# A change to a kernel

A Trainium2 kernel in raw Bass. Each change is traced through the code before it is run; then its result is given, and at the end why.

## The inputs

From the reference program:

~~~python
D_MODEL = 1024
BATCH = 1
SEQ = 256
DEPTH = 2
CHUNK = 64
Q_BLOCK = 128
NORM_EPS = 1e-6
RWKV_HEADS = 8
RWKV_HEAD_DIM = 64
RWKV_WIDTH = RWKV_HEADS * RWKV_HEAD_DIM
DECAY_LORA = 64
ICLR_LORA = 64
GATE_LORA = 128
DECAY_SCALE = math.exp(-0.5)
LNX_EPS = 64e-5
MLA_HEADS = 8
Q_LORA = 384
KV_LORA = 256
QK_NOPE = 64
QK_ROPE = 32
V_HEAD = 64
ROPE_THETA = 10000.0
D_FF = 2816
N_EXPERTS = 8
TOP_K = 2
D_FF_EXPERT = 3584
N_DENSE = (DEPTH + 1) // 2
N_MOE = DEPTH // 2
SHIFT_SIZES = (RWKV_WIDTH, RWKV_WIDTH, RWKV_WIDTH, DECAY_LORA, ICLR_LORA, GATE_LORA)
REST_SIZES = (Q_LORA, KV_LORA, QK_ROPE, D_MODEL, D_MODEL)
SHIFT_WIDTH = sum(SHIFT_SIZES)
IN_WIDTH = SHIFT_WIDTH + sum(REST_SIZES)
HEAD_DIM = 64
A_HEADS = 8
IDX_HEADS = 4
IDX_DIM = 64
TOPK_MAX = 256
B_HEADS = 4
B_VDIM = 2 * HEAD_DIM
D_A = A_HEADS * HEAD_DIM
D_B = B_HEADS * B_VDIM
FFN_HIDDEN = -(-8 * D_MODEL // (3 * 256)) * 256
EPS = 1e-6
DENSE_Q_BLOCK = 128
SPARSE_Q_BLOCK = 32
POS_OFFSET_MAX = 4096
def setup_inputs(seed=0):
    out = dict(first_inputs(seed))
    for name, value in second_inputs(seed + 1).items():
        if name != "x":
            out[name + "_2"] = value
    return out
def setup_inputs(seed=0):
    import zlib
    import numpy as np
    out = dict(_drawn_inputs(seed))
    spreads = {}
    factors = {'a0': 3.275,
     'k_k': 4.222,
     'lnx_g': 3.534,
     'lnx_b': 4.752,
     'q_norm': 7.506,
     'kv_norm': 3.501,
     'router_b': 3.096,
     'a_q_norm_2': 8.0,
     'a_k_norm_2': 8.0,
     'idx_k_norm_2': 3.684,
     'b_q_norm_2': 4.416,
     'b_k_norm_2': 4.991,
     'b_subln_2': 3.488}
    for name, (base, spread) in spreads.items():
        noise = np.random.default_rng([zlib.crc32(name.encode()), seed]).standard_normal(out[name].shape)
        drawn = base * np.exp(spread * noise) if base else spread * noise
        out[name] = __import__('jax').numpy.asarray(drawn.astype(out[name].dtype))
    for name, factor in factors.items():
        out[name] = (out[name] * factor).astype(out[name].dtype)
    return out
~~~

## The kernel

This version passes the check below. Parts that the changes do not touch are left out, as marked.

~~~python
import math
from contextlib import ExitStack
import numpy as np
import concourse.bass as bass
import concourse.mybir as mybir
F32 = mybir.dt.float32
I32 = mybir.dt.int32
ALU = mybir.AluOpType
ACT = mybir.ActivationFunctionType
AX = mybir.AxisListType
P = 128
T = 256
TT = T // P
D = 1024
KD = D // P
# ... lines 16 to 26 left out
EXPERTS = 8
FW = 256
SLOTS = 6
NB = 4
MLA_SCALE = 96 ** -0.5
HEAD_SCALE = 64 ** -0.5
# ... lines 33 to 47 stand in the diff
ROUND = 1.5 * 2 ** 23
CONST = {}
# ... lines 50 to 56 stand in the diff
V1 = {}
_at = 0
for _n, _w in [("ada_b0", 24), ("ada_b1", 24), ("norm_mix", 8), ("norm_ffn", 8), ("tshift_mu", 14), ("w0", 4),
# ... lines 60 to 84 left out
def constants():
    k = np.zeros((P, NCONST), np.float32)
    def put(name, a, rows=slice(0, P)):
        at, w = CONST[name]
        k[rows, at:at + w] = a
# ... lines 90 to 113 left out
    f = np.zeros((P, 2), np.float32)
    f32, f64 = np.float32(10000) ** (-np.arange(0, 32, 2, dtype=np.float32) / np.float32(32)), \
        np.float32(1) / np.float32(10000) ** (np.arange(0, 64, 2, dtype=np.float32) / np.float32(64))
    f[64:96, 0] = np.tile(f32, 2)
    f[:, 1] = np.tile(f64, 4)
    put("freq", f)
    put("eps", np.array([EPS, LNX_EPS, 1e-12], np.float32)[None, :])
# ... lines 121 to 127 stand in the diff
    def __init__(self, n):
        self.n, self.pos, self.done, self.per = n, 0, [0] * n, 0
    def next(self):
        b = self.pos % self.n
        self.pos += 1
# ... lines 133 to 136 left out
        self.pos = -(-self.pos // self.n) * self.n
        self.before, self.per = list(self.done), per
# ... lines 139 to 142 left out
def build(nc, A, out):
    ctx = ExitStack()
    with ctx:
        def sb(name, shape, dt=F32):
            return ctx.enter_context(nc.sbuf_tensor(name, shape, dt))
# ... lines 148 to 156 left out
        w4 = sb("w4", [P, 20 * 1024])
        sh = sb("sh", [P, SHIFT_M, T])
        qa = sb("qa", [P, 6, T])
        sg = sb("sg", [P, 16, T])
        state = sb("state", [P, RJ, 64])
        xrhs = sb("xrhs", [P, 512])
        mod = sb("mod", [P, 24])
        mod_next = sb("mod_next", [P, 24])
        gain = sb("gain", [P, 8])
        cpad = sb("cpad", [P, KD, 43])
        small = sb("small", [P, 128])
        pc = sb("pc", [P, RJ, NCH])
# ... lines 169 to 175 stand in the diff
        ring_loaded = [sem(f"ring_loaded{i}") for i in range(SLOTS)]
        ring_used = [sem(f"ring_used{i}") for i in range(SLOTS)]
        filled = [sem(f"filled{i}") for i in range(NB + 4)]
        drained = [sem(f"drained{i}") for i in range(NB + 4)]
        dve_step, act_step = sem("dve_step"), sem("act_step")
        silu_ready = sem("silu_ready")
        acc_full = sem("acc_full")
        angles = sem("angles")
        selected, ids_ready, grouped, weighted = sem("selected"), sem("ids_ready"), sem("grouped"), sem("weighted")
        cw_copied = sem("cw_copied")
        y_full, y_drained = sem("y_full"), sem("y_drained")
# ... lines 187 to 225 left out
        sent, heard, used_banks = {}, {}, {}
        def one(name):
            sent[name] = sent.get(name, 0) + 1
            return 1
# ... lines 230 to 236 left out
            def read_out(key):
                b, k, per = used_banks[key]
                return drained[b], count(k + 1, per)
            def full(key):
                b, k, per = used_banks[key]
                return filled[b], count(k + 1, per)
            def stepped():
                steps[0] += 1
                return steps[0]
            return reg, count, next_of, read_out, full, stepped
        def psum_of(key):
            return area[used_banks[key][0]]
        def reader_of(key):
            return drained[used_banks[key][0]]
# ... lines 251 to 257 left out
        def c(name, lo=0, hi=None):
            a, w = CONST[name]
            return con[:, a + lo:a + (w if hi is None else hi)]
        def over(ap, n):
            return ap.unsqueeze(1).to_broadcast([ap.shape[0], n, ap.shape[-1]])
        ident, blk = c("ident"), c("blk")
# ... lines 264 to 305 left out
        sil = tiles(1, 4)
        hgT = W4[:, 0:KD * NJ * P].rearrange("p (k s) -> p k s", k=KD)
        y_at = KD * NJ * P
# ... lines 309 to 329 stand in the diff
        rl = W4[:, 12 * 1024:12 * 1024 + 1536].rearrange("p (h n) -> p h n", h=4)
        sc, wk, gt, eq = (W4[:, 14 * 1024 + i * 384:14 * 1024 + (i + 1) * 384] for i in range(4))
        selm = W4[:, 14 * 1024 + 1536:14 * 1024 + 1920]
# ... lines 333 to 335 left out
        oA2, oB2 = tiles(18, 4), tiles(19, 4)
        mrg2, tmp2 = tiles(12, 8), tiles(14, 4)
# ... lines 338 to 345 stand in the diff
            if tag[0] == "A":
                return sm2, pb2, pT2, oA2, selm, HEAD_SCALE, 8, 1
# ... lines 348 to 350 left out
        def _(pe):
            reg, count, next_of, read_out, full, stepped = counts_of("pe")
            banks, beside, slots = Turns(NB), ([3], [0] * 4), Turns(SLOTS)
            release = []
            def mm(o, lhsT, rhs, start=True, stop=True, last=False, skip=False):
                ins = nc.tensor.matmul(o, lhsT, rhs, start=start, stop=stop, skip_group_check=skip)
                if release and not last:
                    ins.then_inc(ring_used[release.pop(0)], 1)
                return ins
            def take(key):
                b, k, per = used_banks[key] = banks.next()
                if k or per:
                    pe.wait_ge(drained[b], count(k, per))
                return bank[b], filled[b]
            def take_beside(key, among=range(4)):
                at, used = beside
# ... lines 367 to 375 left out
            def piece(kc, n=None):
                s, k, per = slots.next()
                n = n or 2048 // kc
                pe.wait_ge(ring_loaded[s], count(k + 1, per) * 16)
                return s, (lambda k0, lo, hi: ring[:, s, k0 * n + lo:k0 * n + hi])
# ... lines 381 to 384 left out
            def sumsq(tag, groups, src=sq, take=take):
                pe.wait_ge(squared, next_of("squared"))
                for g, js in enumerate(groups):
                    t, f = take(tag + (g,))
                    contract(t[:, 0:T], len(js), lambda k: ones[:, :], lambda k: src[:, js[k], :]).then_inc(f, 1)
# ... lines 390 to 409 left out
            def attention(tag, q_of, k_of, v_of, rows, take_scores):
# ... lines 411 to 418 left out
                for hd in range(n):
# ... lines 420 to 431 left out
                    mm(t[rows(hd), P:T], v_of(hd, 1), pT[:, hd % 2, T:T + P], False, True, last=True,
                       skip=True).then_inc(f, 1)
            def norm_sums(tag, take=take):
                place = []
                def pair(p):
# ... lines 437 to 448 left out
            def project(tag, kt, src, pair=None):
                n = 2048 // kt
                for q in range(D // n):
                    s, w = piece(kt)
                    for m in range(n // P):
                        at = q * (n // P) + m
# ... lines 455 to 496 left out
            def ffn(key, pair):
                n = FF // FW
                for i in range(n):
                    ffn_up(key + (i,), i == 0)
                    for b in range(0 if i else 4):
                        mm(accum[:, 2 * b:2 * b + 2, :].rearrange("p m t -> p (m t)"), zeros, con[:, 0:512],
                           True, False, skip=True)
# ... lines 504 to 571 stand in the diff
                for a in range(TT):
                    for g in range(2):
                        t, f = take(("hnat", a, g))
                        for i in range(4):
                            ins = nc.tensor.transpose(t[:, i * P:(i + 1) * P], h[:, g * 4 + i, a * P:(a + 1) * P], ident)
# ... lines 577 to 583 left out
                mm(t[:, 16:24], ones[:, :], router["sel"](1), False, True, last=True).then_inc(f, 1)
                pe.wait_ge(*read_out(("hnat", 1, 1)))
                pe.wait_ge(grouped, next_of("grouped"))
                for lo, hi in GATHER:
                    for k in range(KD):
                        t, f = take(("gather", lo, k))
# ... lines 590 to 596 stand in the diff
                            ins = mm(t[:, n * T + a * P:n * T + (a + 1) * P],
                                     router[name](a)[:, r:r + 1].to_broadcast([P, P]), ident, last=True)
                    ins.then_inc(f, 1)
# ... lines 600 to 618 stand in the diff
                        ins.then_inc(acc_full, one("acc_full"))
                    if m in (3, 5, 7):
# ... lines 621 to 625 left out
            nc.tensor.transpose(t[:, 0:KD], c_rows, ident[0:KD, 0:KD]).then_inc(f, 1)
# ... lines 627 to 639 left out
            first = norm_sums(("n1", 0))
# ... lines 641 to 646 left out
            for v in range(3):
                t, f = take(("vec", v))
                nc.tensor.transpose(t[:, 0:P], vrow[:, v, :], ident).then_inc(f, 1)
            mod_columns(0, 0)
            for l in range(2):
                rest_at, mods_at, held = [0], [0], [None]
                def rest_tile():
# ... lines 654 to 659 left out
                    lo, M, at = tile
# ... lines 661 to 871 left out
            first = norm_sums(("m1", 0))
# ... lines 873 to 984 left out
        def _(act):
            reg, count, next_of, read_out, full, stepped = counts_of("act")
            def fn(o, i, f, **kw):
                return nc.scalar.activation(o, i, f, **kw)
# ... lines 989 to 992 left out
            def root(keys, buf, n, eps=0):
                at = 0
# ... lines 995 to 1064 left out
            for l in range(2):
# ... lines 1066 to 1179 left out
                fn(ysq[:, :, :], yT[:, :, :], ACT.Square).then_inc(squared, one("squared"))
# ... lines 1181 to 1203 left out
                else:
# ... lines 1205 to 1208 left out
                    for a in range(TT):
                        for g in range(2):
                            act.wait_ge(*full(("hnat", a, g)))
                            fn(h_nat[:, a, g * 512:(g + 1) * 512], psum_of(("hnat", a, g))[:, 0:512], ACT.Copy
                               ).then_inc(reader_of(("hnat", a, g)), 1)
                    for lo, hi in GATHER:
                        for k in range(0, KD, 2):
# ... lines 1216 to 1233 stand in the diff
            nc.scalar.activation(small[:, 4:8], psum_of(("lam",))[:, 0:4], ACT.Exp
                                 ).then_inc(reader_of(("lam",)), 1)
            x_squares()
            for l in range(2):
                root([(("m1", l, 0), 1)], rs, D)
                def head_squares(i):
                    g, n = HN_GROUPS[i]
                    fn(sq2[:, 0:n, :], qk[:, g:g + n, :], ACT.Square).then_inc(squared, one("squared"))
# ... lines 1242 to 1336 left out
        def _(dve):
            reg, count, next_of, read_out, full, stepped = counts_of("dve")
            gates = Turns(1)
            V = nc.vector
            def tt(o, a, b, op):
                return V.tensor_tensor(o, a, b, op)
            def ts(o, a, s1, s2=None, op0=ALU.mult, op1=ALU.add):
                return V.tensor_scalar(o, a, s1, s2, op0, op1) if s2 is not None else V.tensor_scalar(o, a, s1, None, op0)
            def stt(o, a, s, b, op0, op1):
                return V.scalar_tensor_tensor(out=o, in0=a, scalar=s, in1=b, op0=op0, op1=op1)
            MUL, ADD, SUB = ALU.mult, ALU.add, ALU.subtract
# ... lines 1348 to 1373 left out
            def attention(tag, lam=None):
# ... lines 1375 to 1385 left out
                def normed(u):
# ... lines 1387 to 1392 left out
                    if comps == 2 and u % 2:
# ... lines 1394 to 1397 left out
                        stt(p0[:, P:3 * P], p[:, P:3 * P], r[:, 1:2], p0[:, P:3 * P], MUL, ADD).then_inc(probs, one("probs"))
# ... lines 1399 to 1411 left out
            def pick(s, m, k, gt_, eq_, cum_, st):
                ts(gt_, s, m, op0=ALU.is_gt).then_inc(dve_step, 1)
                dve.wait_ge(dve_step, stepped())
                ts(eq_, s, m, op0=ALU.is_equal).then_inc(dve_step, 1)
                dve.wait_ge(dve_step, stepped())
                V.tensor_reduce(small[:, st:st + 1], gt_, AX.X, ADD).then_inc(dve_step, 1)
                dve.wait_ge(dve_step, stepped())
                ts(small[:, st:st + 1], small[:, st:st + 1], -1.0, float(k)).then_inc(dve_step, 1)
                dve.wait_ge(dve_step, stepped())
                n = s.shape[-1]
                V.tensor_tensor_scan(cum_, c("reset")[:, 1:2].to_broadcast([P, n]), eq_, 0.0, MUL, ADD).then_inc(dve_step, 1)
                dve.wait_ge(dve_step, stepped())
                ts(cum_, cum_, small[:, st:st + 1], op0=ALU.is_le).then_inc(dve_step, 1)
# ... lines 1425 to 1429 left out
            def gated_hidden(key, n):
                for i in range(n):
                    for m in range(2):
# ... lines 1433 to 1435 left out
                        _, k, per = gates.next()
                        dve.wait_ge(silu_ready, count(k + 1, per))
# ... lines 1438 to 1454 stand in the diff
                dve.wait_ge(selected, sent["selected"])
                dve.wait_ge(*full(("pos",)))
# ... lines 1457 to 1477 stand in the diff
                            ins = ts(pick_in[:, a, j * P + lo:j * P + hi], c("iota", at, at + hi - lo),
                                     router["posr"](a)[:, r:r + 1], op0=ALU.is_equal)
                ins.then_inc(grouped, one("grouped"))
                dve.wait_ge(router_exp, next_of("router_exp"))
                for a in range(TT):
                    tt(router["e"](a), router["e"](a), router["sel"](a), MUL).then_inc(dve_step, 1)
                    dve.wait_ge(dve_step, stepped())
                    V.tensor_reduce(small[:, 29:30], router["e"](a), AX.X, ADD).then_inc(dve_step, 1)
                    dve.wait_ge(dve_step, stepped())
                    V.reciprocal(small[:, 29:30], small[:, 29:30]).then_inc(dve_step, 1)
# ... lines 1488 to 1508 stand in the diff
            V.memset(vrow[:, :, :], 0.0).then_inc(vectors_zeroed, one("vectors_zeroed"))
            def rotary_angles():
                dve.wait_ge(consts_in, next_of("consts_in", 16))
                dve.wait_ge(pos_in, next_of("pos_in", 32))
                V.tensor_copy(pos_f[:, 0:2, :], pos_i[:, :, :]).then_inc(dve_step, 1)
                dve.wait_ge(dve_step, stepped())
                for b in range(2):
                    for k, (add_turn, add_angle) in enumerate(((0.25, math.pi / 2), (0.0, 0.0))):
                        o = turn[:, 2 * b + k, :]
                        n_ = turns[:, 0, :]
                        ts(o, pos_f[:, b, :], c("freq")[:, b:b + 1]).then_inc(dve_step, 1)
                        dve.wait_ge(dve_step, stepped())
                        ts(n_, o, 1.0 / TWO_PI, add_turn).then_inc(dve_step, 1)
                        dve.wait_ge(dve_step, stepped())
                        ts(n_, n_, ROUND, op0=ADD).then_inc(dve_step, 1)
                        dve.wait_ge(dve_step, stepped())
                        ts(n_, n_, -ROUND, op0=ADD).then_inc(dve_step, 1)
                        dve.wait_ge(dve_step, stepped())
                        stt(o, n_, -TWO_PI_HI, o, MUL, ADD).then_inc(dve_step, 1)
                        dve.wait_ge(dve_step, stepped())
                        stt(o, n_, -(TWO_PI - TWO_PI_HI), o, MUL, ADD).then_inc(dve_step, 1)
                        dve.wait_ge(dve_step, stepped())
                        ts(o, o, add_angle, op0=ADD).then_inc(dve_step, 1)
                        dve.wait_ge(dve_step, stepped())
                        ts(o, o, 3.1415925, -3.1415925, ALU.min, ALU.max).then_inc(dve_step, 1)
                        dve.wait_ge(dve_step, stepped())
                ts(small[:, 126:127], turn[:, 0, 0:1], 1.0).then_inc(angles, one("angles"))
            for k in range(0, KD, 2):
                dve.wait_ge(*full(("xT", k)))
                t = psum_of(("xT", k))
                V.tensor_copy(x[:, k:k + 2, :], t[:, 0:512].rearrange("p (j t) -> p j t", t=T)).then_inc(reader_of(("xT", k)), 1)
            dve.wait_ge(*read_out(("xT", 6)))
            for l in range(2):
                if l == 0:
                    rotary_angles()
                    for v in range(3):
                        dve.wait_ge(*full(("vec", v)))
                        t = psum_of(("vec", v))
                        V.tensor_copy(pv[:, v, :], t[:, 0:P]).then_inc(reader_of(("vec", v)), 1)
# ... lines 1548 to 1716 left out
                tt(kpe[pe_rows, 1, :], qa[pe_rows, 5, :], rope[pe_rows, 0, :], MUL).then_inc(dve_step, 1)
# ... lines 1718 to 1721 left out
                V.tensor_copy(krot[pe_rows, :, :], kpe[pe_rows, 0:1, :].to_broadcast([32, 8, T])).then_inc(roped, one("roped"))
                for m in range(KD):
                    dve.wait_ge(*full(("ya", l, m)))
                    t = psum_of(("ya", l, m))
                    tt(mrg1[:, m, :], t[:, 0:T], sg[:, m, :], MUL).then_inc(reader_of(("ya", l, m)), 1)
# ... lines 1727 to 1729 left out
                for m in range(KD):
                    dve.wait_ge(*full(("yb", l, m)))
                    t = psum_of(("yb", l, m))
                    tt(tmp1[:, m % 4, :], t[:, 0:T], sg[:, 8 + m, :], MUL).then_inc(reader_of(("yb", l, m)), 1)
# ... lines 1734 to 1736 left out
                for m in range(KD):
                    dve.wait_ge(*full(("wo", l, m)))
                    t = psum_of(("wo", l, m))
                    stt(x[:, m, :], t[:, 0:T], mod[:, 16 + m:17 + m], x[:, m, :], MUL, ADD).then_inc(reader_of(("wo", l, m)), 1)
# ... lines 1741 to 1745 left out
                else:
                    for a in range(TT):
                        dve.wait_ge(*full(("logits", a)))
                        t = psum_of(("logits", a))
                        V.tensor_copy(router["lg"](a), t[:, 0:8]).then_inc(reader_of(("logits", a)), 1)
                        dve.wait_ge(*read_out(("logits", a)))
                        V.max(router["m8"](a), router["lg"](a)).then_inc(dve_step, 1)
                        dve.wait_ge(dve_step, stepped())
                        ins = ts(small[:, 24 + a:25 + a], router["m8"](a)[:, 0:1], -1.0)
                        if a == 0:
                            ins.then_inc(dve_step, 1)
# ... lines 1757 to 1772 stand in the diff
                    ins = stt(x[:, m, :], accum[:, m, :], mod[:, 16 + m:17 + m], x[:, m, :], MUL, ADD)
                    if m % 2:
                        ins.then_inc(x_ready, one("x_ready"))
                dve.wait_ge(x_ready, sent["x_ready"])
# ... lines 1777 to 1783 left out
            for l in range(2):
                tt(small[:, 8 + l:9 + l], small[:, 5 + 2 * l:6 + 2 * l], small[:, 4 + 2 * l:5 + 2 * l], SUB).then_inc(dve_step, 1)
                dve.wait_ge(dve_step, stepped())
                ts(small[:, 8 + l:9 + l], small[:, 8 + l:9 + l], -LAM_INIT[l], op0=ADD).then_inc(dve_step, 1)
                dve.wait_ge(dve_step, stepped())
            dve.wait_ge(x_ready, sent["x_ready"])
            for l in range(2):
                full_norm(("m1", l, 0), h, col2(l, "attn_norm", 0, 8), h_ready, "h_ready")
                for g, n in HN_GROUPS:
# ... lines 1793 to 1799 left out
                    dve.wait_ge(headscaled, sent["headscaled"])
# ... lines 1801 to 1876 left out
        def _(sp_):
            reg, count, next_of, read_out, full, stepped = counts_of("sp")
            slots = Turns(SLOTS)
            def load(src, kc, n):
                s, k, per = slots.next()
                if k or per:
                    sp_.wait_ge(ring_used[s], k + reg[0] * per if per else k)
                sp_.dma_start(ring[:, s, 0:kc * n].rearrange("p (c n) -> p c n", c=kc), src).then_inc(ring_loaded[s], 16)
            def rows(w):
# ... lines 1886 to 1904 left out
            for l in range(2):
# ... lines 1906 to 1910 left out
                for what in FILL_ALL:
                    if what == "R":
                        if tile % 2 == 0:
                            at, n, _ = B1_REST[tile // 2]
# ... lines 1915 to 1927 left out
                    ffn(A["ffn_w1"][0], A["ffn_w3"][0], A["ffn_w2"][0])
                else:
# ... lines 1930 to 1945 stand in the diff
            for l in range(2):
                for at, n, kind in B2_PIECES:
                    load(rows(A["w_in_2"][l])[:, :, at:at + n], 8, n)
# ... lines 1949 to 1954 left out
        def _(pool):
            def vector_in(v, row, src, n=P, col=0):
                r = src.shape[0] if len(src.shape) == 2 else 1
                pool.dma_start(vrow[row:row + r, v, col:col + n],
                               src if len(src.shape) == 2 else src.unsqueeze(0)).then_inc(vectors_in, 16)
# ... lines 1960 to 1976 left out
            for l in range(2):
                if l:
                    b, k, _ = used_banks["g", 0, 3]
# ... lines 1980 to 2001 left out
    arrays, A = {}, {}
# ... lines 2003 to 2005 left out
        A[name] = nc.dram_tensor(f"in_{name}_dram", a.shape, _mybir.dt.from_np(a.dtype), kind="ExternalInput").ap()
# ... lines 2007 to 2010 left out
~~~

## The check

Each version is built for the chip and then run in the instruction-level simulator with its race detector on. The run must end, and the outputs must be finite and agree with the reference within bounds. A version can fail by a data race, a semaphore race, a deadlock, NaN or inf, wrong values, a read of memory that it has not written, or a refusal by the build. The simulator fills memory that was never written with NaN and refuses most reads of bytes that still belong to an earlier tile.

## Change 1, to the kernel above

~~~diff
--- before.py
+++ after.py
@@ -33,15 +33,30 @@
 K_SEL = 64
 NEG = -1.0e30
 GONE = -3.0e38
-JOBS = [[(0, 128, 0, 0)], [(0, 128, 0, 128)], [(0, 128, 1, 0)], [(0, 128, 1, 128)],
-        [(0, 128, 2, 0)], [(0, 64, 2, 128), (64, 128, 7, 0)],
-        [(0, 128, 3, 0)], [(0, 128, 4, 0)], [(0, 128, 5, 0)], [(0, 128, 6, 0)]]
-GROUPS = [([0], [0, 1]), ([1], [2, 3]), ([2, 7], [4, 5]), ([3], [6]), ([4], [7]), ([5], [8]), ([6], [9])]
-PAIRS = GROUPS[0:2]
+PLACES = [256, 192, 128, 128, 128, 96, 96, 32, 32]
+JOBS = [[(0, 128, 0, 0)], [(0, 128, 0, 128)], [(0, 96, 5, 0), (96, 128, 7, 0)],
+        [(0, 128, 1, 0)], [(0, 64, 1, 128), (64, 128, 1, 128)], [(0, 96, 6, 0), (96, 128, 8, 0)],
+        [(0, 128, 2, 0)], [(0, 128, 3, 0)], [(0, 128, 4, 0)]]
+HALVED = 4
+GROUPS = [([0, 1], [2]), ([3, 4], [5]), ([], [6]), ([], [7]), ([], [8])]
 NJ = len(JOBS)
+ROW_AT = [0, 128, -96, 64]
 CHUNKS_E = FF_E // FW
 UNITS = [(g, i) for g in range(len(GROUPS)) for i in range(CHUNKS_E)]
 GATHER = [(0, 512), (512, 1024), (1024, NJ * P)]
+NP = len(PLACES)
+def columns_of(j):
+    return [(lo + a, min(lo + b, hi), r) for lo, hi, r, _ in JOBS[j] for a, b in ((0, 64), (64, 96)) if lo + a < hi] \
+        if len(JOBS[j]) > 1 else [(0, P, JOBS[j][0][2])]
+def places_of(j):
+    return sorted({r for _, _, r, _ in JOBS[j]})
+def up_pieces(g):
+    pair, singles = GROUPS[g]
+    order = [(w, JOBS[pair[0]][0][2]) for w in ("moe_w1", "moe_w3")] if pair else []
+    return order + [(w, r) for j in singles for w in ("moe_w1", "moe_w3") for r in places_of(j)]
+def down_pieces(g):
+    pair, singles = GROUPS[g]
+    return ([JOBS[pair[0]][0][2]] if pair else []) + [r for j in singles for r in places_of(j)]
 UNSEL = 1024.0
 TWO_PI = 2 * math.pi
 TWO_PI_HI = 6.28125
@@ -50,7 +65,7 @@
 _at = 0
 for _n, _w in [("ident", P), ("blk", P), ("strict", P), ("incl", P), ("lvl0t", P), ("lvl", 6 * P),
                ("rot64", P), ("rot96", 96), ("mla", 384), ("causal", 384), ("reset", T), ("freq", 2),
-               ("tri", P), ("iota", T), ("iota_p", 3), ("index", EXPERTS), ("pick_q", 12), ("eps", 3)]:
+               ("tri", P), ("iota", T), ("iota_p", 4), ("index", EXPERTS), ("pick_q", 12), ("eps", 3)]:
     CONST[_n] = (_at, _w)
     _at += _w
 NCONST = _at
@@ -121,7 +136,7 @@
     put("pick_q", i % 32 == np.arange(12)[None, :])
     put("tri", i < j)
     put("iota", np.arange(T)[None, :] + 0 * i)
-    put("iota_p", np.concatenate([i, i + P, np.where(i < 64, i + P, i - 64)], 1))
+    put("iota_p", np.concatenate([i + n for n in ROW_AT], 1))
     put("index", np.arange(EXPERTS)[None, :] + 0 * i)
     return k
 class Turns:
@@ -169,7 +184,7 @@
         iwt = sb("iwt", [P, TT, 4])
         up = sb("up", [P, 2, 512])
         rt = sb("rt", [P, 72])
-        rank_ids = sb("rank_ids", [P, EXPERTS], I32)
+        place_ids = sb("place_ids", [P, NP], I32)
         bank = [ctx.enter_context(nc.psum_tensor(f"bank{i}", [P, 512], F32)) for i in range(NB)]
         accum = ctx.enter_context(nc.psum_tensor("accum", [P, KD, T], F32))
         area = [b[:, :] for b in bank] + [accum[:, 2 * i:2 * i + 2, :].rearrange("p j t -> p (j t)") for i in range(4)]
@@ -309,21 +324,14 @@
         h_nat = W4[:, y_at + 4096:y_at + 6144].rearrange("p (a n) -> p a n", a=TT)
         pick_in = W4[:, y_at + 6144:y_at + 6144 + TT * NJ * P].rearrange("p (a s) -> p a s", a=TT)
         pick_out = sh[:, 0:NJ, :]
-        sil_e, hid_e, hidT = sg[:, 8:12, :], sg[:, 12:16, :], qa[:, 0:4, :]
+        sil_e, hid_e, hidT = sg[:, 4:10, :], sg[:, 10:16, :], qa[:, 0:2, :]
+        cw_rows = qa[:, 2:6, :]
         rk = up[:, 0, :]
-        oneh, rtmp8 = (rk[:, i:i + 64].rearrange("p (r e) -> p r e", e=EXPERTS) for i in (128, 192))
+        oneh, ptmp, left = (rk[:, i:i + NP * EXPERTS].rearrange("p (r e) -> p r e", e=EXPERTS) for i in (128, 200, 272))
         def y_of(j):
             return W4[:, y_at + j * 1024:y_at + (j + 1) * 1024]
-        def y_bank(j):
-            g = [j in js for _, js in GROUPS].index(True)
-            js = GROUPS[g][1]
-            return js.index(j) if len(js) == 2 else (g + 1) % 2
-        def y_acc(j):
-            b = y_bank(j)
-            return accum[:, 4 * b:4 * b + 4, :].rearrange("p j t -> p (j t)")
-        def y_before(g):
-            mine = {y_bank(j) for j in GROUPS[g][1]}
-            return max([j + 1 for j in range(GROUPS[g][1][0]) if y_bank(j) in mine], default=0)
+        def y_part(n):
+            return accum[:, 4 * (n % 2):4 * (n % 2) + 4, :].rearrange("p j t -> p (j t)")
         qk, qkr = tiles(0, 20), tiles(5, 20)
         avn, bvn = (slot4(i).rearrange("p (a n) -> p a n", a=TT) for i in (10, 11))
         sq2, rs2, rtmp = sh[:, 0:4, :], sh[:, 4:8, :], sh[:, 8:12, :]
@@ -338,8 +346,9 @@
         router = dict(lg=lambda a: small[:, 32 + 8 * a:40 + 8 * a], m8=lambda a: small[:, 48 + 8 * a:56 + 8 * a],
                       e=lambda a: small[:, 64 + 8 * a:72 + 8 * a], comb=lambda a: small[:, 104 + 8 * a:112 + 8 * a],
                       sel=lambda a: rk[:, 8 * a:8 * a + 8], pos=lambda a: rk[:, 16 + 8 * a:24 + 8 * a],
-                      posr=lambda a: rk[:, 48 + 8 * a:56 + 8 * a], cwr=lambda a: rk[:, 64 + 8 * a:72 + 8 * a],
-                      unsel=rk[:, 96:112], key=rk[:, 32:40], rank=rk[:, 40:48], ids=rk[:, 80:88])
+                      posr=lambda a: rk[:, 344 + NP * a:344 + NP * a + NP],
+                      cwr=lambda a: rk[:, 362 + NP * a:362 + NP * a + NP],
+                      unsel=rk[:, 96:112], most=rk[:, 40:41], ids=rk[:, 380:380 + NP])
         def attention_plan(tag):
             if tag[0] == "mla":
                 return sm1, pb1, pT1, oT1, c("mla"), MLA_SCALE, 8, 1
@@ -504,68 +513,81 @@
                     if i:
                         ffn_down(key + (i - 1,), (i - 1) % 2)
                 ffn_last(key + (n - 1,), (n - 1) % 2, pair)
-            def expert_up_pair(g, i):
-                ts = [take(("gu", g, i, m)) for m in range(2)]
-                j = GROUPS[g][1][0]
-                for half in range(2):
-                    s, w = piece(8)
-                    for m, (b, f) in enumerate(ts):
+            def expert_up(g, i):
+                pair, singles = GROUPS[g]
+                if pair:
+                    ts = [take(("gu", g, i, m)) for m in range(2)]
+                    at, n = pair[0] * P, PLACES[JOBS[pair[0]][0][2]]
+                    for half in range(2):
+                        s, w = piece(8)
+                        for m, (b, f) in enumerate(ts):
+                            for k in range(KD):
+                                ins = mm(b[:, half * T:half * T + n], w(k, m * P, (m + 1) * P), hgT[:, k, at:at + n],
+                                         k == 0, k == KD - 1, last=half == 1 and k == KD - 1)
+                            if half:
+                                ins.then_inc(f, 1)
+                        release.append(s)
+                for j in singles:
+                    b, f = take(("gu", g, i, 2))
+                    for half in range(2):
+                        held = {r: piece(8) for r in places_of(j)}
                         for k in range(KD):
-                            ins = mm(b[:, half * T:(half + 1) * T], w(k, m * P, (m + 1) * P),
-                                     hgT[:, k, j * P:(j + 2) * P], k == 0, k == KD - 1, last=half == 1 and k == KD - 1)
-                        if half:
-                            ins.then_inc(f, 1)
-                    release.append(s)
-            def expert_up(g, i):
-                ranks, js = GROUPS[g]
-                ts = [take(("gu", g, i, t)) for t in range(len(js))]
-                for half in range(2):
-                    held = {}
-                    for j, (b, f) in zip(js, ts):
-                        for _, _, r, _ in JOBS[j]:
-                            if r not in held:
-                                held[r] = piece(8)
-                        for k in range(KD):
-                            for lo, hi, r, _ in JOBS[j]:
+                            for lo, hi, r in columns_of(j):
                                 ins = mm(b[lo:hi, half * FW:(half + 1) * FW], hgT[:, k, j * P + lo:j * P + hi],
                                          held[r][1](k, 0, FW), k == 0, k == KD - 1, last=half == 1 and k == KD - 1,
                                          skip=True)
-                        if half:
-                            ins.then_inc(f, 1)
-                    release.extend(s for s, _ in held.values())
+                        release.extend(s for s, _ in held.values())
+                    ins.then_inc(f, 1)
             def expert_turn(g, i):
-                for t, j in enumerate(GROUPS[g][1]):
-                    pe.wait_ge(*read_out(("gu", g, i, t)))
+                for j in GROUPS[g][1]:
+                    pe.wait_ge(*read_out(("gu", g, i, 2)))
                     b, f = take(("ht", j, i))
                     for m in range(2):
-                        ins = nc.tensor.transpose(b[:, m * P:(m + 1) * P],
-                                                  hid_e[:, 2 * (i % 2) + t, m * P:(m + 1) * P], ident)
+                        ins = nc.tensor.transpose(b[:, m * P:(m + 1) * P], hid_e[:, 3 * (i % 2) + 2, m * P:(m + 1) * P], ident)
                     ins.then_inc(f, 1)
+            parts = [0]
+            def next_part():
+                n = parts[0]
+                parts[0] += 1
+                if n > 1:
+                    pe.wait_ge(y_drained, n - 1)
+                return y_part(n)
             def expert_down(g, i):
-                if i == 0 and y_before(g):
-                    pe.wait_ge(y_drained, y_before(g))
-                held = {}
-                for t, j in enumerate(GROUPS[g][1]):
-                    for _, _, r, _ in JOBS[j]:
-                        if r not in held:
-                            held[r] = piece(2)
-                    pair = GROUPS[g] in PAIRS
-                    if not pair:
-                        pe.wait_ge(*read_out(("ht", j, i)))
+                pair, singles = GROUPS[g]
+                if pair:
+                    s, w = piece(2)
+                for t, j in enumerate(pair):
+                    o = next_part()
                     for k in range(2):
-                        if pair and t == 0:
+                        if t == 0:
                             pe.wait_ge(*read_out(("gu", g, i, k)))
-                        hT = hid_e[:, 2 * (i % 2) + k, t * P:(t + 1) * P] if pair else hidT[:, 2 * (i % 2) + t, k * P:(k + 1) * P]
+                        hT = hid_e[:, 3 * (i % 2) + k, :]
                         for n in range(2):
-                            for lo, hi, r, _ in JOBS[j]:
-                                ins = mm(y_acc(j)[lo:hi, n * 512:(n + 1) * 512], hT[:, lo:hi],
-                                         held[r][1](k, n * 512, (n + 1) * 512), i == 0 and k == 0, i == CHUNKS_E - 1 and k == 1, last=k == 1 and n == 1, skip=True)
-                    if i == CHUNKS_E - 1:
-                        ins.then_inc(y_full, one("y_full"))
-                release.extend(s for s, _ in held.values())
+                            if j == HALVED:
+                                ins = mm(o[64 * n:64 * n + 64, 0:512], hT[:, P:P + 64], w(k, n * 512, (n + 1) * 512),
+                                         k == 0, k == 1, last=k == 1 and n == 1, skip=True)
+                            else:
+                                ins = mm(o[:, n * 512:(n + 1) * 512], hT[:, t * P:(t + 1) * P], w(k, n * 512, (n + 1) * 512),
+                                         k == 0, k == 1, last=k == 1 and n == 1, skip=True)
+                    ins.then_inc(y_full, one("y_full"))
+                if pair:
+                    release.append(s)
+                for j in singles:
+                    o = next_part()
+                    held = {r: piece(2) for r in places_of(j)}
+                    pe.wait_ge(*read_out(("ht", j, i)))
+                    for k in range(2):
+                        for n in range(2):
+                            for lo, hi, r in columns_of(j):
+                                ins = mm(o[lo:hi, n * 512:(n + 1) * 512], hidT[:, i % 2, k * P + lo:k * P + hi],
+                                         held[r][1](k, n * 512, (n + 1) * 512), k == 0, k == 1, last=k == 1 and n == 1,
+                                         skip=True)
+                    ins.then_inc(y_full, one("y_full"))
+                    release.extend(s for s, _ in held.values())
             def combine(m, js):
                 for j in js:
-                    ins = mm(accum[:, m, :], y_of(j)[:, m * P:(m + 1) * P], pick_out[:, j, :], j == 0, j == NJ - 1,
+                    rows, at = (slice(0, P), m) if j != HALVED else (slice(0, 64), m) if m < 4 else (slice(64, P), m - 4)
+                    ins = mm(accum[:, m, :], y_of(j)[rows, at * P:(at + 1) * P], pick_out[rows, j, :], j == 0, j == NJ - 1,
                              last=j == NJ - 1, skip=True)
                 return ins
             def experts(norm):
@@ -590,7 +612,7 @@
                         contract(t[:, 0:hi - lo], TT, lambda a: h_nat[:, a, k * P:(k + 1) * P],
                                  lambda a: pick_in[:, a, lo:hi]).then_inc(f, 1)
                 pe.wait_ge(weighted, next_of("weighted"))
-                for r in range(EXPERTS):
+                for r in range(NP):
                     t, f = take(("row", r))
                     for n, name in enumerate(("posr", "cwr")):
                         for a in range(TT):
@@ -600,19 +622,21 @@
                 pe.wait_ge(*read_out(("gather", GATHER[-1][0], KD - 2)))
                 pe.wait_ge(*read_out(("gather", GATHER[-1][0], KD - 1)))
                 for n, (g, i) in enumerate(UNITS):
-                    pair = GROUPS[g] in PAIRS
-                    expert_up_pair(g, i) if pair else expert_up(g, i)
+                    expert_up(g, i)
                     if n:
                         expert_down(*UNITS[n - 1])
-                    if not pair:
-                        expert_turn(g, i)
-                pe.wait_ge(y_drained, NJ - 1)
-                pe.wait_ge(*read_out(("row", EXPERTS - 1)))
-                combine(0, range(NJ - 1))
+                    expert_turn(g, i)
+                pe.wait_ge(*read_out(("row", NP - 1)))
+                total = CHUNKS_E * NJ
+                pe.wait_ge(y_drained, total - 1)
+                early = [m for m in range(KD) if m // 4 != (total - 1) % 2]
+                for m in early[:3]:
+                    combine(m, range(NJ - 1))
                 expert_down(*UNITS[-1])
-                pe.wait_ge(y_drained, NJ)
+                combine(early[3], range(NJ - 1))
+                pe.wait_ge(y_drained, total)
                 for m in range(KD):
-                    if m:
+                    if m not in early:
                         combine(m, range(NJ - 1))
                     ins = combine(m, [NJ - 1])
                     if m % 2:
@@ -1216,18 +1240,19 @@
                             act.wait_ge(*full(("gather", lo, k)))
                             fn(hgT[:, k, lo:hi], psum_of(("gather", lo, k))[:, 0:hi - lo], ACT.Copy
                                ).then_inc(reader_of(("gather", lo, k)), 1)
-                    for r in range(EXPERTS):
+                    for r in range(NP):
                         act.wait_ge(*full(("row", r)))
-                        fn(hid_e[:, r % 4, :], psum_of(("row", r))[:, T:2 * T], ACT.Copy).then_inc(cw_copied, one("cw_copied"))
-                    for n, (g, i) in enumerate(UNITS):
-                        for t, j in enumerate(GROUPS[g][1]):
+                        fn(cw_rows[:, r % 4, :], psum_of(("row", r))[:, T:2 * T], ACT.Copy).then_inc(cw_copied, one("cw_copied"))
+                    for g, i in UNITS:
+                        for t in (0, 1) if GROUPS[g][0] else ():
+                            n = PLACES[JOBS[GROUPS[g][0][0]][0][2]]
                             act.wait_ge(*full(("gu", g, i, t)))
-                            fn(sil_e[:, 2 * (i % 2) + t, :], psum_of(("gu", g, i, t))[:, 0:FW], ACT.Silu
-                               ).then_inc(silu_ready, 1)
-                        for t, j in enumerate(GROUPS[g][1]) if GROUPS[g] not in PAIRS else ():
+                            fn(sil_e[:, 3 * (i % 2) + t, 0:n], psum_of(("gu", g, i, t))[:, 0:n], ACT.Silu).then_inc(silu_ready, 1)
+                        for j in GROUPS[g][1]:
+                            act.wait_ge(*full(("gu", g, i, 2)))
+                            fn(sil_e[:, 3 * (i % 2) + 2, :], psum_of(("gu", g, i, 2))[:, 0:FW], ACT.Silu).then_inc(silu_ready, 1)
                             act.wait_ge(*full(("ht", j, i)))
-                            fn(hidT[:, 2 * (i % 2) + t, :], psum_of(("ht", j, i))[:, 0:FW], ACT.Copy
-                               ).then_inc(reader_of(("ht", j, i)), 1)
+                            fn(hidT[:, i % 2, :], psum_of(("ht", j, i))[:, 0:FW], ACT.Copy).then_inc(reader_of(("ht", j, i)), 1)
                 x_squares()
             root([(("nf", 0), 1)], rs, D)
             act.wait_ge(*full(("lam",)))
@@ -1438,17 +1463,23 @@
                         tt(hid[:, i % 2, m, :], t[:, T:2 * T], sil[:, b, :], MUL).then_inc(reader_of(key + (i, m)), 1)
             def ffn(key):
                 gated_hidden(key, FF // FW)
-            def drain_y(g):
-                for j in GROUPS[g][1]:
+            def add_y(g, i):
+                pair, singles = GROUPS[g]
+                for j in pair + singles:
+                    n = 512 if j == HALVED else D
                     dve.wait_ge(y_full, next_of("y_full"))
-                    V.tensor_copy(y_of(j), y_acc(j)).then_inc(y_drained, one("y_drained"))
-            def by_rank(dst, values):
-                tt(rtmp8, oneh, values.unsqueeze(1).to_broadcast([P, EXPERTS, EXPERTS]), MUL).then_inc(dve_step, 1)
-                dve.wait_ge(dve_step, stepped())
-                V.tensor_reduce(dst, rtmp8, AX.X, ADD).then_inc(dve_step, 1)
+                    part = y_part(sent.get("y_drained", 0))[:, 0:n]
+                    if i:
+                        ins = tt(y_of(j)[:, 0:n], part, y_of(j)[:, 0:n], ADD)
+                    else:
+                        ins = V.tensor_copy(y_of(j)[:, 0:n], part)
+                    ins.then_inc(y_drained, one("y_drained"))
+            def by_place(dst, values):
+                tt(ptmp, oneh, values.unsqueeze(1).to_broadcast([P, NP, EXPERTS]), MUL).then_inc(dve_step, 1)
+                dve.wait_ge(dve_step, stepped())
+                V.tensor_reduce(dst, ptmp, AX.X, ADD).then_inc(dve_step, 1)
                 dve.wait_ge(dve_step, stepped())
             def route():
-                square = [P, EXPERTS, EXPERTS]
                 for a in range(TT):
                     pick(router["lg"](a), router["m8"](a)[:, 1:2], 2, router["sel"](a), small[:, 88:96], small[:, 96:104], 28)
                 ts(router["unsel"], rk[:, 0:16], -UNSEL, UNSEL, MUL, ADD).then_inc(selected, one("selected"))
@@ -1457,21 +1488,30 @@
                 t = psum_of(("pos",))
                 tt(rk[:, 16:32], t[:, 0:16], router["unsel"], ADD).then_inc(dve_step, 1)
                 dve.wait_ge(dve_step, stepped())
-                stt(router["key"], t[:, 16:24], float(EXPERTS), c("index"), MUL, SUB).then_inc(reader_of(("pos",)), 1)
+                stt(left[:, 0, :], t[:, 16:24], float(EXPERTS), c("index"), MUL, SUB).then_inc(reader_of(("pos",)), 1)
                 dve.wait_ge(*read_out(("pos",)))
-                key, index = router["key"], c("index")
-                tt(rtmp8, key.unsqueeze(1).to_broadcast(square), key.unsqueeze(2).to_broadcast(square), ALU.is_gt
-                   ).then_inc(dve_step, 1)
-                dve.wait_ge(dve_step, stepped())
-                V.tensor_reduce(router["rank"], rtmp8, AX.X, ADD).then_inc(dve_step, 1)
-                dve.wait_ge(dve_step, stepped())
-                tt(oneh, router["rank"].unsqueeze(1).to_broadcast(square), index.unsqueeze(2).to_broadcast(square),
-                   ALU.is_equal).then_inc(dve_step, 1)
-                dve.wait_ge(dve_step, stepped())
-                by_rank(router["ids"], index)
-                V.tensor_copy(rank_ids[:, :], router["ids"]).then_inc(ids_ready, one("ids_ready"))
+                for r, rows in enumerate(PLACES):
+                    V.tensor_reduce(router["most"], left[:, r, :], AX.X, ALU.max).then_inc(dve_step, 1)
+                    dve.wait_ge(dve_step, stepped())
+                    ts(oneh[:, r, :], left[:, r, :], router["most"], op0=ALU.is_equal).then_inc(dve_step, 1)
+                    dve.wait_ge(dve_step, stepped())
+                    if r < NP - 1:
+                        stt(left[:, r + 1, :], oneh[:, r, :], -float(EXPERTS * rows), left[:, r, :], MUL, ADD).then_inc(dve_step, 1)
+                        dve.wait_ge(dve_step, stepped())
+                by_place(router["ids"], c("index"))
+                V.tensor_copy(place_ids[:, :], router["ids"]).then_inc(ids_ready, one("ids_ready"))
+                shape = [P, NP, EXPERTS]
+                V.tensor_copy(rk[:, 48:56], left[:, 0, :]).then_inc(dve_step, 1)
+                dve.wait_ge(dve_step, stepped())
+                tt(left, left, rk[:, 48:56].unsqueeze(1).to_broadcast(shape), SUB).then_inc(dve_step, 1)
+                dve.wait_ge(dve_step, stepped())
                 for a in range(TT):
-                    by_rank(router["posr"](a), router["pos"](a))
+                    stt(ptmp, left, 1.0 / EXPERTS, router["pos"](a).unsqueeze(1).to_broadcast(shape), MUL, ADD).then_inc(dve_step, 1)
+                    dve.wait_ge(dve_step, stepped())
+                    tt(ptmp, ptmp, oneh, MUL).then_inc(dve_step, 1)
+                    dve.wait_ge(dve_step, stepped())
+                    V.tensor_reduce(router["posr"](a), ptmp, AX.X, ADD).then_inc(dve_step, 1)
+                    dve.wait_ge(dve_step, stepped())
                 for j, parts in enumerate(JOBS):
                     for lo, hi, r, at in parts:
                         for a in range(TT):
@@ -1488,21 +1528,21 @@
                     dve.wait_ge(dve_step, stepped())
                     ts(router["comb"](a), router["e"](a), small[:, 29:30]).then_inc(dve_step, 1)
                     dve.wait_ge(dve_step, stepped())
-                    by_rank(router["cwr"](a), router["comb"](a))
+                    by_place(router["cwr"](a), router["comb"](a))
                 ts(small[:, 30:31], small[:, 29:30], 1.0).then_inc(weighted, one("weighted"))
                 for lo, hi in GATHER:
                     for k in range(1, KD, 2):
                         dve.wait_ge(*full(("gather", lo, k)))
                         V.tensor_copy(hgT[:, k, lo:hi], psum_of(("gather", lo, k))[:, 0:hi - lo]
                                       ).then_inc(reader_of(("gather", lo, k)), 1)
-                for r in range(EXPERTS):
+                for r in range(NP):
                     dve.wait_ge(*full(("row", r)))
                     dve.wait_ge(cw_copied, next_of("cw_copied"))
                     b = psum_of(("row", r))
                     for j, lo, hi, at in [(j, lo, hi, at) for j, parts in enumerate(JOBS) for lo, hi, q, at in parts if q == r]:
-                        n = 2 if hi - lo < P else at // P
+                        n = ROW_AT.index(at - lo)
                         ins = stt(pick_out[lo:hi, j, :], b[lo:hi, 0:T], c("iota_p", n, n + 1)[lo:hi, :],
-                                  hid_e[lo:hi, r % 4, :], ALU.is_equal, MUL)
+                                  cw_rows[lo:hi, r % 4, :], ALU.is_equal, MUL)
                     ins.then_inc(reader_of(("row", r)), 1)
             V.memset(ones[:, :], 1.0)
             V.memset(cpad[:, :, :], 0.0).then_inc(cpad_zeroed, one("cpad_zeroed"))
@@ -1757,16 +1797,17 @@
                             dve.wait_ge(dve_step, stepped())
                     ins.then_inc(logits_ready, one("logits_ready"))
                     route()
-                    for n, (g, i) in enumerate(UNITS):
-                        for t, j in enumerate(GROUPS[g][1]):
+                    for u, (g, i) in enumerate(UNITS):
+                        for t in ((0, 1) if GROUPS[g][0] else ()) + (2,):
+                            n = FW if t == 2 else PLACES[JOBS[GROUPS[g][0][0]][0][2]]
                             dve.wait_ge(*full(("gu", g, i, t)))
                             _, k, per = gates.next()
                             dve.wait_ge(silu_ready, count(k + 1, per))
-                            tt(hid_e[:, 2 * (i % 2) + t, :], psum_of(("gu", g, i, t))[:, FW:2 * FW],
-                               sil_e[:, 2 * (i % 2) + t, :], MUL).then_inc(reader_of(("gu", g, i, t)), 1)
-                        if i == 0 and g:
-                            drain_y(g - 1)
-                    drain_y(len(GROUPS) - 1)
+                            tt(hid_e[:, 3 * (i % 2) + t, 0:n], psum_of(("gu", g, i, t))[:, FW:FW + n],
+                               sil_e[:, 3 * (i % 2) + t, 0:n], MUL).then_inc(reader_of(("gu", g, i, t)), 1)
+                        if u:
+                            add_y(*UNITS[u - 1])
+                    add_y(*UNITS[-1])
                 for m in range(KD):
                     if m % 2 == 0:
                         dve.wait_ge(acc_full, next_of("acc_full"))
@@ -1930,16 +1971,15 @@
                     sp_.wait_ge(ids_ready, next_of("ids_ready"))
                     expert = {}
                     def expert_down(g, i):
-                        for r in GROUPS[g][0]:
+                        for r in down_pieces(g):
                             load(A["moe_w2"][0, bass.ds(expert[r], 1), i * FW:(i + 1) * FW, :].rearrange(
                                 "o (c p) n -> p (o c) n", p=P), 2, D)
                     for n, (g, i) in enumerate(UNITS):
-                        for r in GROUPS[g][0] if i == 0 else ():
-                            expert[r] = sp_.value_load(rank_ids[0:1, r:r + 1], min_val=0, max_val=EXPERTS - 1)
-                        for w in ("moe_w1", "moe_w3"):
-                            for r in GROUPS[g][0]:
-                                load(A[w][0, bass.ds(expert[r], 1), :, i * FW:(i + 1) * FW].rearrange(
-                                    "o (c p) n -> p (o c) n", p=P), 8, FW)
+                        for r in down_pieces(g) if i == 0 else ():
+                            expert[r] = sp_.value_load(place_ids[0:1, r:r + 1], min_val=0, max_val=EXPERTS - 1)
+                        for w, r in up_pieces(g):
+                            load(A[w][0, bass.ds(expert[r], 1), :, i * FW:(i + 1) * FW].rearrange(
+                                "o (c p) n -> p (o c) n", p=P), 8, FW)
                         if n:
                             expert_down(*UNITS[n - 1])
                     expert_down(*UNITS[-1])
~~~

### Trace

1. The diff in order.
- Constants: `PLACES` (9), `JOBS` (NJ 10 to 9), `HALVED = 4`, `GROUPS`, `ROW_AT`, and helpers.
- `iota_p` goes from 3 to 4 columns; `rank_ids` becomes `place_ids` [128, 9].
- Views: `sil_e` = sg 4:10, `hid_e` = sg 10:16, `hidT` = qa 0:2, `cw_rows` = qa 2:6; `oneh`, `ptmp`, `left` in `rk`; `y_part(n)` replaces `y_acc`.
- Router offsets in `rk`.
- PE: `expert_up`, `expert_turn`, `next_part`, `expert_down`, `combine`; then the row loop and the tail with `early`.
- ACT: row copies to `cw_rows`, Silu tiles 0, 1, 2, and the `hidT` copy.
- DVE: `add_y` accumulates in SBUF; `by_place`; `route`; the unit loop.
- SP: loads by `up_pieces` and `down_pieces`.

2. `rk` layout (512 wide). `oneh` 128:200, `ptmp` 200:272, `left` 272:344, `posr` 344:362, `cwr` 362:380, `ids` 380:389, `most` 40, and a copy of `left[:, 0]` at 48:56. Sel 0:16, pos 16:32 and unsel 96:112 lie below. Nothing overlaps. `left[:, 0]` is written by the `stt` from `pos` and waited for before the loop. Each later row is written in the trip before it, with a `dve_step` wait. Closed.

3. Do nine places hold every routing? `left` is 8*count - index, reduced by 8*rows per take, so values differ mod 8 and `is_equal` picks one expert. With eight experts of 64 tokens, places 0 to 6 serve seven and the two 32s serve the eighth. With 256 and 256, place 0 takes one, 192 leaves 64, and the next 128 takes it. With three near 171, the leftover of about 43 after a 128 goes to another 128. The offset `(left[r] - left[0]) / 8` is minus the rows already taken, so `pos` is relative to the place. Negative positions match no iota. These cases close.

4. Row duplicates. Job 4 is `(0, 64, 1, 128), (64, 128, 1, 128)`: `at - lo` is 128 and 64, both in `ROW_AT`. Jobs 2 and 5 give 0 and 96 to 128 give -96. `columns_of(2)` yields (0,64), (64,96), (96,128), so outputs start at 0, 64 and 96, each a legal column tile. In the halved down product, `o[64 * n:64 * n + 64, 0:512]` puts columns 0-511 in rows 0-63 and 512-1023 in rows 64-127. `combine` reads rows 0:64 for m < 4 and 64:128 otherwise, both operands alike. Closed.

5. Weight ring. For group 0, SP loads w1/r0, w3/r0, then w1/5, w1/7, w3/5, w3/7. PE takes the two pair pieces, then two per half in sorted order: the same sequence. Down takes r0, 5, 7 on both sides. At most two slots are held by a job, with a few releases pending, out of six, and non-last matmuls emit those. Closed.

6. Banks and the two-parity buffers. Unit 0 takes gu0, gu1, gu2, ht: four banks. Groups 2 to 4 take two per unit. DVE and ACT visit tiles 0, 1, 2 alike, so `silu_ready` counts match. `hid_e` parity of unit u is rewritten after `gu` of u+2 fills, and PE issued `expert_down(u)` before that; the Trainium skill's TensorE page states that matmuls complete in program order. `CHUNKS_E` is 14, so parity alternates across groups. Each row r's bank was freed by DVE's read of row r-4, which also frees `cw_rows[:, r % 4]`. Whether anything else holds sg 4:8 at this time is in left-out lines.

7. Partial products. `next_part` for n = 2 waits `y_drained >= 1`, so part 0 is drained before its half is reused; n = 125 waits 124. The drains come after `gu` of the following unit, which PE has already issued. No cycle.

8. Does `add_y` read `y_of(j)` after its own earlier write has landed? In group 0 three parts separate the two accesses, and the wait on n-1 covers part n-3. In groups 2 to 4 a unit has one part: `tt(y_of(j)[:, 0:n], part, y_of(j)[:, 0:n], ADD)` for part n reads what part n-1 wrote, while PE waited only for parts up to n-2. No semaphore seen orders the pair; only the DVE queue does, with the `hid_e` multiply between them. The Trainium skill's VectorE page says a same-engine read after write is not safe by the DRAIN, but also that one intervening DVE op removes the stale read it measured. This is a possible race report; whether the detector counts queue order here is not shown by the printed lines. The values would be right.

9. The tail. `total` = 14 * 9 = 126; `(total - 1) % 2` = 1, so `early` = [0, 1, 2, 3]. The wait on 125 has drained part 124, the last user of accum half 0. The last part, 125, goes to half 1. So `combine` on m = 0 to 3 does not touch undrained data, and y_of(0) to y_of(7) are final. Placement is sound.

10. Are the four open groups independent? `accum` is [128, 8, 256] fp32: each m takes 1 KiB, so m = 0 and 1 share a 2 KiB bank, and so do 2 and 3. `combine(m, ...)` passes `start` as `j == 0`. Trips:
- `combine(0, range(8))`: j = 0 starts, j = 1 to 7 add; the bits of columns 0-255 are set, the group is left open for job 8.
- `combine(1, range(8))`: j = 0 has start=True in the same bank, over all quadrants.

The Trainium skill's PSUM page states that a `first_mm` matmul clears the written bits of the whole 2 KiB bank on the quadrants it writes, data staying, and that the other open group's next matmul then overwrites instead of adding. So the bits of m = 0 are now clear and those of m = 1 set again.
- `combine(2, range(8))` opens the second bank.
- `expert_down(*UNITS[-1])` writes half 1 only and restores nothing.
- `combine(3, range(8))` starts in the bank of m = 2 and clears its bits.

11. The closing loop: for m = 0, `combine(0, [NJ - 1])` is one matmul with start=False. It finds the bits clear and overwrites jobs 0 to 7 with job 8 alone. m = 1 adds correctly, m = 2 is overwritten likewise, m = 3 adds. For m = 4 to 7 each group is closed by job 8 before the next one starts, so those are right. The removed code opened only m = 0 in advance and finished it before m = 1 started, which kept its bits. `skip=True` on these calls bypasses the group check.

12. Size of the effect. Place 8 is a 32-row place, often holding few or no live rows, while jobs 0 to 7 carry nearly all of the expert output. Feature blocks 0 and 2 of x (256 of 1024 features) lose almost all of the MoE contribution, which then enters the second program's layers through `stt(x[:, m, :], accum[:, m, :], ...)`. The values are finite: the bank was written throughout.

13. Weighing. The bank-wide clear of step 10 occurs on every schedule and yields wrong numbers. The same-queue accumulation of step 8 is the only rival; if the detector demands a semaphore there it would report first, but values are unaffected and an operation stands between. The forecast is finite values that disagree with the reference.

Verdict before the run: it gives wrong values (chance of passing: 4 in 100).

### Result

The version failed with a data race.

~~~text
RaceCondition: Single-core race (core 0)
READ(w4) without proper synchronization with prior op WRITE(w4) which is DVE instruction #939, but this READ is only synchronized with DVE instructions through #938.
Prior Instruction I-15824 : DVE TensorCopy wait:S[y_full]>=85 out=[dt.float32@w4_set+15360:[[20480, 128], [1, 1024]]] in=[dt.float32@accum_set:[[2048, 128], [1, 1024]]]  update:S[y_drained]++1
Current Instruction I-15829 : DVE TensorTensor wait:S[y_full]>=86 out=[dt.float32@w4_set+15360:[[20480, 128], [1, 1024]]] in=[dt.float32@accum_set+1024:[[2048, 128], [1, 1024]], dt.float32@w4_set+15360:[[20480, 128], [1, 1024]]] op=AluOpType.add  update:S[y_drained]++1
~~~

## Trying a fix

Step 8 names this: in `add_y`, #939 wrote `y_of(6)`; the next DVE instruction to touch it reads it after `y_full` 86, which covers `y_drained` only to 84 and DVE instructions only through #938. It needs a wait for 85. Steps 10 and 11's clear by `combine` remains behind it, so it is mended too.

~~~diff
--- before.py
+++ after.py
@@ -588,5 +588,5 @@
                 for j in js:
                     rows, at = (slice(0, P), m) if j != HALVED else (slice(0, 64), m) if m < 4 else (slice(64, P), m - 4)
-                    ins = mm(accum[:, m, :], y_of(j)[rows, at * P:(at + 1) * P], pick_out[rows, j, :], j == 0, j == NJ - 1,
+                    ins = mm(accum[:, m, :], y_of(j)[rows, at * P:(at + 1) * P], pick_out[rows, j, :], j == 0 and m % 2 == 0, j == NJ - 1,
                              last=j == NJ - 1, skip=True)
                 return ins
@@ -1471,4 +1471,5 @@
                     part = y_part(sent.get("y_drained", 0))[:, 0:n]
                     if i:
+                        dve.wait_ge(y_drained, sent["y_drained"])
                         ins = tt(y_of(j)[:, 0:n], part, y_of(j)[:, 0:n], ADD)
                     else:
~~~

Every accumulating add now waits for all earlier increments of `y_drained`, all made by DVE itself, so no cycle arises. In `combine` only even m clears its bank; the following odd m finds its 256 columns clear and overwrites, and no open group loses its bits. The counts are unchanged. The remaining risk is a fault past part 85 or in the second program, where left-out lines reuse `sg`; a pass is likelier than not. Chance of passing: 80 in 100.

The patched version passed the check.

The run confirms that the `y_drained` wait closes the race and that nothing else fails behind it; the patched version was not run on a chip. The `combine` hunk was not tested alone, so its need is not proven by a run. The wait adds more order than needed in groups 0 and 1, where the copy or add three parts back was already covered. The change itself is kept whole.

## Why change 1 failed

The rule behind the message is that on VectorE a wait or an explicit drain must order a same-engine read after write; queue order does not. Before the change the sums were kept in PSUM by matmuls and DVE only copied each finished one out, so it never read back its own write to `y_of(j)`.

On a chip, the Trainium skill's VectorE page reports that one intervening DVE op removed the stale read it measured. The `hid_e` multiply stands between, so harm is unlikely, though this pair was not run on a chip.

The trace in hindsight. Step 8 found the pair and the short wait, then called it "a possible race report"; step 13 ranked it below the bank clear because "values are unaffected". Both left open whether queue order might count. The printed code pointed the other way: `pick` and `route` follow their dependent DVE writes with a semaphore wait, mostly `dve.wait_ge(dve_step, stepped())`. The missing order is fixed by the counts, and the first add of group 2 comes long before the combine at part 125, so the race is met first.

Step 12 is false where it takes job 8 for place 8. `JOBS[8]` is `[(0, 128, 4, 0)]`, place 4 with 128 rows; place 8 sits in job 5. Its claim that blocks 0 and 2 lose almost all of the MoE contribution therefore has no support.

Steps 10 and 11 hold by the Trainium skill's PSUM page, but no run showed that fault's effect: the first run stopped before it. The patched version lacks it. Its `j == 0 and m % 2 == 0` starts a bank with its even m alone, and the odd m that follows finds its bits clear and overwrites there with its first matmul, so all four early groups can stay open.

To carry over. When accumulation moves from PSUM into an SBUF read-modify-write on VectorE, count for the shortest group whether a semaphore wait covers the engine's own previous write; right values do not make an unordered pair pass the race detector.
